# A change to a kernel

A Trainium2 kernel in raw Bass. Each change is traced through the code before it is run; then its result is given, and at the end why.

## The inputs

From the reference program:

~~~python
D_MODEL = 1024
BATCH = 1
SEQ = 256
DEPTH = 1
N_META = 16
CHUNK = 128
Q_BLOCK = 128
PAD = CHUNK - N_META
D_SSD = 2 * D_MODEL
SSD_HEAD_DIM = 64
H_SSD = D_SSD // SSD_HEAD_DIM
SSD_GROUPS = 4
D_STATE = 128
CONV_K = 4
CONV_DIM = D_SSD + 2 * SSD_GROUPS * D_STATE
H_ATT = 16
ATT_HEAD_DIM = 64
D_ATT = H_ATT * ATT_HEAD_DIM
N_COLS = D_SSD + CONV_DIM + H_SSD + D_ATT + 3 * D_ATT + H_ATT + 2 * D_MODEL
EPS = 1e-6
DEPTH_2 = 2
CONV_CH = 512
N_HEADS = 8
HEAD_DIM = 64
ATTN_CH = N_HEADS * HEAD_DIM
D_MIX = CONV_CH + ATTN_CH
D_IN = 2 * CONV_CH + 3 * ATTN_CH
CONV_K_2 = 31
GRID_W = 64
WIN_R = 8
WIN_C = 16
Q_CB = 16
N_CB = GRID_W // Q_CB
BAND_C = Q_CB + WIN_C
D_FF = 2816
N_EXPERTS = 8
TOP_K = 2
D_FF_EXPERT = 3584
MOE_BLK = 128
N_DENSE = (DEPTH_2 + 1) // 2
N_MOE = DEPTH_2 // 2
D_PLE = 256
LN_EPS = 1e-5
DEEPNORM_ALPHA = (2.0 * DEPTH_2) ** 0.25
DEEPNORM_BETA = (8.0 * DEPTH_2) ** -0.25
_drawn_inputs = setup_inputs
def setup_inputs(seed=0):
    out = dict(first_inputs(seed))
    for name, value in second_inputs(seed + 1).items():
        if name != "x":
            out[name + "_2"] = value
    return out
def setup_inputs(seed=0):
    import zlib
    import numpy as np
    out = dict(_drawn_inputs(seed))
    spreads = {}
    factors = {'b_in_2': 5.729,
     'conv_b_2': 5.953,
     'conv_ln_g_2': 7.331,
     'conv_ln_b_2': 14.11,
     'rpb_2': 64.0,
     'ple_gate_b_2': 25.535,
     'b_out_2': 3.403}
    for name, (base, spread) in spreads.items():
        noise = np.random.default_rng([zlib.crc32(name.encode()), seed]).standard_normal(out[name].shape)
        drawn = base * np.exp(spread * noise) if base else spread * noise
        out[name] = __import__('jax').numpy.asarray(drawn.astype(out[name].dtype))
    for name, factor in factors.items():
        out[name] = (out[name] * factor).astype(out[name].dtype)
    return out
~~~

## The kernel

This version passes the check below. Parts that the changes do not touch are left out, as marked.

~~~python
from contextlib import ExitStack
import numpy as np
import concourse.bass as bass
from concourse import mybir
ALU = mybir.AluOpType
ACT = mybir.ActivationFunctionType
AX = mybir.AxisListType
F32 = mybir.dt.float32
I32 = mybir.dt.int32
F32R = mybir.dt.float32r
P = 128
D = 1024
KT = D // P
SEQ, META = 256, 16
# ... lines 15 to 20 left out
H_ATT = 16
# ... lines 22 to 24 left out
D_FF, D_FFE, N_EXP, D_PLE = 2816, 3584, 8, 256
FF_TILES = D_FF // P
FF_STEPS = FF_TILES // 2
E_STEPS = D_FFE // 512
# ... lines 29 to 32 left out
HALF, QUARTER = P // 2, P // 4
HEAVY_RANKS, SMALL_RANKS, MAX_TRIPS = (1, 2, 0), (4, 3, 5, 6), 6
N_SMALL = len(SMALL_RANKS)
TILED = tuple(2 if rank == 3 else 4 for rank in SMALL_RANKS)
MID_STEPS, HEAVY_STEPS, SMALL_STEPS = 2 * E_STEPS, 3 * E_STEPS, N_SMALL * E_STEPS
LATE_RING, LATE_HI, LOOK = 9, 4, 3
TRIP = LATE_RING * -(-E_CHUNKS // LATE_RING)
ROW_64, ROW_3, ROW_QUARTERS, SPARE_ROW = 3 * P, 3 * P + HALF, 4 * P, 4 * P + 3 * QUARTER
# ... lines 41 to 48 stand in the diff
XBC_CHUNKS, Z_FIRST, GATE_FIRST, WPS_FIRST = 12, 12, 20, 24
L1_FIRST, L1_SPLIT = 32, 20
WPA_FIRST, WO_FIRST = 52, 56
XBC_HI_SLOTS, L1_HI_SLOTS = 3, 2
# ... lines 53 to 59 stand in the diff
LAYER_CHUNKS, CONV_AT, MIX_AT, GATE_AT = 21, 10, 13, 17
SHIFTS, TAP_STEPS = 4, 8
STACK_W = SEQ + 4 * (TAP_STEPS - 1)
UP_W = 288
FF_ORDER = [c for s in range(FF_STEPS) for c in [("w1", s), ("w3", s)] + ([("w2", s - 1)] if s else [])]
# ... lines 65 to 67 left out
LAYER_FIRST = (L1_CHUNKS, L1_CHUNKS + LAYER_CHUNKS + 3 * FF_STEPS)
FF_FIRST = L1_CHUNKS + LAYER_CHUNKS
FIRST_SLOT = N_DENSE % RING
# ... lines 71 to 77 stand in the diff
V_TAP, TAPS = V_RT + KT * N_EXP, 32
V_SM = V_TAP + 2 * TAPS
V_ALL = V_SM + KT * 48
# ... lines 81 to 98 left out
def _merged_order():
    small = []
# ... lines 101 to 105 left out
    heavy = []
# ... lines 107 to 113 left out
    order, small, ahead = [], iter(small), 0
# ... lines 115 to 129 left out
ORDER = _merged_order()
AT = {part: m for m, part in enumerate(ORDER)}
STATIC = len(ORDER)
TURN_AT = [AT["small", t, 3] + 1 for t in range(SMALL_STEPS)]
HEAVY_TURN_AT = [AT["heavy", u + 1, 0] if u < MID_STEPS else AT["heavy", u, 3] + 2 for u in range(HEAVY_STEPS)]
GATHERS = ((ROW_QUARTERS, P), (0, P), (ROW_64, P), (2 * P, P))
# ... lines 136 to 139 left out
def _hi_slots():
    used, slots = [-1, -2, -3, -3], {}
    for m in HEAVY:
# ... lines 143 to 145 left out
        else:
            s = min((0, 2), key=lambda n: max(used[n:n + 2]))
# ... lines 148 to 160 stand in the diff
def in_expert(j, c):
    return (4 + 6 * (j - 1) + c if j else c) if c < 4 else min(4 + 6 * j + c, E_CHUNKS - 6 + c)
# ... lines 163 to 193 left out
class Count:
    def __init__(self, sem, base=0):
        self.sem, self.n, self.base = sem, 0, base
    def on(self, ins, by=1):
        ins.then_inc(self.sem, by)
        self.n += by
# ... lines 200 to 206 stand in the diff
            return ctx.enter_context(nc.semaphore(name))
        def count(name):
# ... lines 209 to 211 left out
        cst = sb("cst", [P, C_ALL])
        vec_at = -(-nc.sbuf_base // 32) * 32
        vec = sb("vec", [P, V_ALL])
        sr = sb("sr", [P, R_ALL])
        row_at = -(-nc.sbuf_base // 32) * 32
        row = sb("row", [P, 6, D])
        bvr_at = -(-nc.sbuf_base // 32) * 32
        bvr = sb("bvr", [P, 2, 512])
# ... lines 220 to 235 left out
        pair_room = sb("pair_room", [P, 2 * P])
        picked = sb("picked", [P, 2 * H_ATT], F32R)
        ncR = sb("ncR", [P, L], F32R)
        ncT = ncR[:, :].bitcast(F32)
# ... lines 240 to 249 left out
        vix = sb("vix", [P, 2])
        g12 = sb("g12", [P, 2, 2])
# ... lines 252 to 261 stand in the diff
        plan_i = sb("plan_i", [P, ID_TRIPS + 1], I32)
        arena_at = -(-nc.sbuf_base // 32) * 32
        arena = sb("arena", [P, 27840])
        def at(off, *shape):
            n = int(np.prod(shape))
            v = arena[:, off:off + n]
            if len(shape) == 2:
                return v.rearrange("p (a b) -> p a b", a=shape[0])
            return v
# ... lines 271 to 290 left out
        cc, rdiag = at(9792, 4, SEQ), at(24064, 2, P)
        k2, q2, v2 = at(10816, 4, SEQ), at(11840, N_HEADS, SEQ), at(26624, 2, 512)
        sc2, p2T, o2 = at(13888, 3, SEQ), at(14656, 2, SEQ), at(15168, 2, 512)
        tb = at(16384, N_HEADS, 6 * GRID_W)
# ... lines 295 to 302 stand in the diff
        quarters_x, halves_x = at(1024, KT, P), at(0, KT, P)
        loop_x, squared = at(2560, KT, HALF), at(8448, 2, D)
        hT_small = [bvr[:, n, 0:SEQ] for n in range(2)]
        hT_64 = at(20736, 2, P)
# ... lines 307 to 352 left out
        ident = cst[:, C_ID:C_ID + P]
# ... lines 354 to 358 left out
        iota = cst[:, C_IOTA:C_IOTA + P]
# ... lines 360 to 368 left out
        ps = [ctx.enter_context(nc.psum_tensor(f"bank{b}", [P, 512], F32)) for b in range(8)]
        def many(ap, n, axis=-1):
            axis = axis % (len(ap.shape) + 1)
            a = ap.unsqueeze(axis)
            shape = list(a.shape)
            shape[axis] = n
            return a.to_broadcast(shape)
        TILE_COLS = [slice(META, META + P), slice(META + P, L), slice(0, META)]
# ... lines 377 to 384 stand in the diff
            sem("tb_in"), sem("pT_in"), sem("ident_stk_in"), sem("values_in"), sem("stored"))
        act, dve = count("act_step"), count("dve_step")
        S = {n: count(n) for n in (
# ... lines 388 to 394 left out
            "ln_done hT_ps hT_done p_ps p_act p_dve dw_ps conv_ready vv_ps vv_done cn_done cq_done cv_ps "
# ... lines 396 to 402 stand in the diff
            if isinstance(value, int):
                assert value >= 0
                if value == 0:
                    return
            eng.wait_ge(S[name].sem, value + S[name].base)
# ... lines 408 to 425 left out
        def late_count(m):
            k, first = m // LATE_RING, PLACE_ORDER[m % LATE_RING]
# ... lines 428 to 449 left out
        def _(sp):
            sp.dma_start(h[:, 0, :], x[0:P, :]).then_inc(ld_x, 16)
            sp.dma_start(h[:, 1, :], x[P:2 * P, :]).then_inc(x_in, 16)
            sp.dma_start(ring[:, 0, :], w_dense[0]).then_inc(ready[0], 16)
            sp.wait_ge(ld_vec, 16)
            sp.wait_ge(ld_cst, 16)
# ... lines 456 to 471 left out
            wait(sp, "router_done", 1)
# ... lines 473 to 490 left out
            wait(sp, "router_done", 2)
            trips = sp.value_load(plan_i[0:1, ID_TRIPS:ID_TRIPS + 1], min_val=1, max_val=MAX_TRIPS)
            with sp.Fori(0, trips) as t:
                e = sp.value_load(plan_i[0:1, bass.ds(t, 1)], min_val=0, max_val=N_EXP - 1)
                for c in range(E_CHUNKS):
                    sp.wait_ge(chunks_used.sem, t * TRIP + (N_DENSE + STATIC - LATE_RING + c + 1))
# ... lines 497 to 505 left out
        def _(pool):
            def load_row(name, index, turn=0):
                s = ROWS_OF[name]
                pool.dma_start(row[:, s, :], rows[index:index + 1, :].to_broadcast([P, D])).then_inc(row_in[s], 16)
# ... lines 510 to 517 left out
            pool.dma_start(bvr[:, :, :], bv.to_broadcast([P, 2, 512])).then_inc(values_in, 16)
# ... lines 519 to 548 left out
            pool.wait_ge(chunks_used.sem, L1_FIRST)
# ... lines 550 to 558 stand in the diff
                pool.dma_start(vm_spread[16 * e:16 * e + META, :, HD * e:HD * e + HD],
# ... lines 560 to 569 left out
            def residual(i):
                pool.wait_ge(row_in[ROWS_OF["b_out"]], 16 * (i + 2) - 16)
                for j in range(2):
                    S["ple_done"].on(pool.tensor_scalar(pre[j], h[:, j, :], ALPHA, None, ALU.mult))
                    pool.wait_ge(S["ple_done"].sem, S["ple_done"].n)
                    S["ple_done"].on(pool.tensor_tensor(pre[j], pre[j], row[:, ROWS_OF["b_out"], :], ALU.add))
            def embed(i):
                for j in range(2):
                    wait(pool, "ple_act", 8 * i + 4 + 2 * j + 2)
                    if i:
                        pool.wait_ge(chunks_used.sem, N_DENSE + EMBED_AT[3 * j])
                    S["ple_done"].on(pool.tensor_tensor(fe[:, j, :], fe[:, j, :], ppx[:, j, :], ALU.mult))
                    if i:
                        pool.wait_ge(chunks_used.sem, N_DENSE + EMBED_AT[3 * j + 1])
                    pool.wait_ge(S["ple_done"].sem, S["ple_done"].n)
                    S["ple_done"].on(pool.tensor_scalar(ppx[:, j, :], h[:, j, :], ALPHA, None, ALU.mult))
                    if i:
                        pool.wait_ge(chunks_used.sem, N_DENSE + EMBED_AT[3 * j + 2])
                    pool.wait_ge(S["ple_done"].sem, S["ple_done"].n)
                    S["ple_done"].on(pool.tensor_tensor(fe[:, j, :], fe[:, j, :], ppx[:, j, :], ALU.add))
            for i in range(2):
# ... lines 591 to 601 left out
                pool.dma_start(tb, tbias[i]).then_inc(tb_in, 16)
# ... lines 603 to 617 left out
                embed(i)
# ... lines 619 to 654 stand in the diff
        def _(pe):
# ... lines 656 to 682 left out
            def split_l1(k):
                c = taken[0]
                if c:
                    wait(pe, "w_lo", c + 2)
                return split_chunk(c, l1_hi(c), k)
            def split_features(n_tiles, bank, cols, free, done, after=None):
                for f in range(n_tiles):
# ... lines 690 to 692 left out
                    t, cs = slice((f % 2) * P, (f % 2 + 1) * P), slice(*cols)
                    if taken[0] == 1:
                        wait(pe, "w_hi", f + 1)
# ... lines 696 to 699 left out
                        wait(pe, "w_lo", f + 1)
                        for k in range(KT):
                            ins = mm(out_, wr[:, k, t], uTh[:, k, cs], start=False, stop=k == KT - 1,
                                     skip_group_check=True)
# ... lines 704 to 753 left out
            for n, t in enumerate((0, 2, 1)):
                wait(pe, "hn_ready", n + 1)
                for k in range(KT):
                    rows = hn[:, t, k * P:(k + 1) * P] if t < 2 else hnm[0:META, k * P:(k + 1) * P]
# ... lines 758 to 781 left out
            def cumulate():
# ... lines 783 to 788 left out
                pe.matmul(ps[6][0:META, 64:96], triu[0:META, 0:META], ad[2], start=True, stop=True,
                          skip_group_check=True)
                pe.matmul(ps[6][:, 96:128], ones[0:META, :], ad[2], start=True, stop=True, skip_group_check=True)
                pe.matmul(ps[6][:, 128:160], ones, ad[0], start=True, stop=True, skip_group_check=True)
                for j in range(2):
                    pe.matmul(ps[7][0:H_SSD, P * j:P * j + P], ad[j], triu, start=True, stop=True,
                              skip_group_check=True)
# ... lines 796 to 1068 left out
            def layer(i):
# ... lines 1070 to 1256 left out
                wait(pe, "places", 1)
# ... lines 1258 to 1267 left out
            for m, (kind, s) in enumerate(FF_ORDER):
                assert taken[0] == FF_FIRST + m
                wait(pe, "w_lo", FF_RESTS + m + 1)
# ... lines 1271 to 1294 left out
                else:
                    bank, free, done = (0, "f_sl", "f1_ps") if kind == "w1" else (2, "f_hid", "f3_ps")
# ... lines 1297 to 1307 left out
            def late_split(m, k):
                wait(pe, "w_lo", MOE_RESTS + HEAVY_NO[m] + 1)
# ... lines 1310 to 1313 left out
            def half_columns(n, width):
                return slice(n * width, (n + 1) * width)
            def tiled_product(n_tiles, out_, x, w, start, stop):
                rows_, width = P // n_tiles, w.shape[1] // n_tiles
                for n in range(n_tiles):
                    ins = mm(out_[rows_ * n:rows_ * n + rows_, :], x, w[:, half_columns(n, width)], start=start, stop=stop,
                             skip_group_check=True)
                return ins
            def gather_list(width):
                for k in range(KT):
                    bank, at_ = (6 + k // 4, k % 4 * P) if width == P else (6, k * HALF)
# ... lines 1325 to 1348 left out
            def static_small(m, t, c):
# ... lines 1350 to 1355 left out
                        wait(pe, "p_xa", EVICTED[l])
                elif c == 4:
# ... lines 1358 to 1363 stand in the diff
                else:
                    small_second(TILED[l], hT_small[t % 2], late_whole(m, 2), j, c - 4)
            def heavy_first(m, u, c):
                d = u - MID_STEPS
                if c == 0:
                    wait(pe, "b_sl", u)
                    if u % E_STEPS == 0 and d < 0:
                        wait(pe, "m_xgv", 2 * (u // E_STEPS) + 2)
                    if d == 0:
# ... lines 1373 to 1378 stand in the diff
                    wait(pe, "b_lo", u)
                x = (xgT, xgR) if d < 0 else big_x
# ... lines 1381 to 1392 left out
            def heavy_second(m, u, half):
                (e, j), d = divmod(u, E_STEPS), u - MID_STEPS
                if half == 0:
                    wait(pe, "b_lo", u + 1)
# ... lines 1397 to 1402 stand in the diff
                    for c in range(2):
                        cs = half_columns(c, 512)
                        ins = split_product(ps[2 + c][:, :], (hidE[:, 2 * half + k, :], hidR[:, 2 * half + k, :]),
                                            (wh[:, k, cs], wr[:, k, cs]), first and k == 0, last and k == 1)
# ... lines 1407 to 1414 left out
            def turn_heavy(u):
                wait(pe, "b_hid", u + 1)
                for b in range(4):
                    ins = pe.transpose(ps[1][:, b * P:(b + 1) * P], hid[:, b * P:(b + 1) * P], ident)
                S["b_tr"].on(ins)
                if u >= MID_STEPS:
                    wait(pe, "b_hid64", u - MID_STEPS + 1)
# ... lines 1422 to 1427 stand in the diff
                elif c < 4:
                    heavy_first(m, step, c)
                else:
                    heavy_second(m, step, c - 4)
# ... lines 1432 to 1435 left out
                if m in GATHER_AT:
                    g = GATHER_AT.index(m)
                    wait(pe, "x_sel", g + 1)
# ... lines 1439 to 1444 left out
                    else:
                        wait(pe, "places", 3)
                    gather_list(GATHERS[g][1])
# ... lines 1448 to 1456 stand in the diff
            wait(pe, "b_hT64", E_STEPS)
# ... lines 1458 to 1463 stand in the diff
                        wait(pe, "s_hT", step)
                        if j == 0:
                            wait(pe, "p_xa", t + (EVICTED[1] + 1))
                    elif c == 4:
                        wait(pe, "s_hT", step + 1)
                        if j == 0:
                            wait(pe, "s_y", t + (N_SMALL + 1))
# ... lines 1471 to 1476 left out
                    if (j, c) == (0, 3):
# ... lines 1478 to 1489 stand in the diff
            def fin(ins):
                act.on(ins)
                a.wait_ge(act.sem, act.n)
            a.dma_start(hm[0:META, :], meta).then_inc(ld_meta, 16)
            a.dma_start(ident, consts[:, C_ID:C_ID + P]).then_inc(ident_stk_in, 16)
            a.dma_start(vec[:, :], vecs).then_inc(ld_vec, 16)
            a.dma_start(cst[:, C_TO:C_ALL], consts[:, C_TO:C_ALL]).then_inc(ld_cst, 16)
            a.dma_start(sr[:, :], srow.to_broadcast([P, R_ALL])).then_inc(ld_small, 16)
            a.wait_ge(dve.sem, 1)
            a.activation(sp2[:, 0, 0:1], neg_half[:, :], ACT.Square)
            for n, t in enumerate((2, 0, 1)):
                a.wait_ge((ld_x, x_in, ld_meta)[t], 16)
# ... lines 1502 to 1506 left out
            a.wait_ge(ld_vec, 16)
# ... lines 1508 to 1513 left out
            def round_l1(c):
                first, slots = (0, XBC_HI_SLOTS) if c < Z_FIRST else (Z_FIRST, L1_HI_SLOTS)
# ... lines 1516 to 1527 left out
            a.wait_ge(ld_small, 16)
# ... lines 1529 to 1888 left out
            wait(a, "m_g", 1)
# ... lines 1890 to 1896 left out
            wait(a, "m_xgv", 2)
            def finished(kind, step, c):
                a.wait_ge(chunks_used.sem, N_DENSE + AT[kind, step, c] + 1)
# ... lines 1900 to 1921 left out
            def copy_list(g):
                wait(a, "p_g", g + 1)
                name, x = (("p_xa", quarters_x), ("b_xa", big_x[0]), ("p_xa", halves_x))[g]
                for n in range(2):
                    S[name].on(a.activation(x[:, 4 * n:4 * n + 4, :], ps[6 + n][:, :].rearrange("p (k n) -> p k n", k=4),
# ... lines 1927 to 1934 stand in the diff
                    if m == AT["small", t, 3] + 1:
                        finished("small", t, 3)
                        silu_small(t, TILED[t // E_STEPS])
# ... lines 1938 to 1965 left out
            wait(a, "router_done", 2)
            trips = a.value_load(plan_i[0:1, ID_TRIPS:ID_TRIPS + 1], min_val=1, max_val=MAX_TRIPS)
            with a.Fori(0, trips) as t:
                wait(a, "p_g", t + (len(GATHERS) + 1))
                S["p_xa"].on(a.activation(loop_x, ps[6][:, :].rearrange("p (k n) -> p k n", k=KT), ACT.Copy))
                for j in range(E_STEPS):
                    step = t * E_STEPS + (SMALL_STEPS + j)
                    a.wait_ge(chunks_used.sem, t * TRIP + (N_DENSE + STATIC + LOOP_AT[j, 3] + 1))
# ... lines 1974 to 1980 stand in the diff
                S["squares"].on(a.activation(squared[:, j, :], fe[:, j, :], ACT.Square, bias=nmax[:, j:j + 1],
                                             accum_out=ss[:, j:j + 1]))
        @block.vector
        def _(v):
            def fin(ins):
                dve.on(ins)
                v.wait_ge(dve.sem, dve.n)
# ... lines 1988 to 2006 left out
            v.wait_ge(ld_vec, 16)
            def rest_dense(c, hi, n_rounded):
                wait(v, "w_hi", n_rounded)
                s = c % RING
                S["w_lo"].on(v.tensor_tensor(wrest[:, s, :], ring[:, s, :], hi.bitcast(F32), ALU.subtract))
# ... lines 2012 to 2018 stand in the diff
            S["small_split"].on(v.tensor_tensor(wsm_lo[:, :, :], vec[:, V_SM:V_SM + KT * 48].rearrange("p (k n) -> p k n", k=KT),
                                                wsm_hi[:, :, :].bitcast(F32), ALU.subtract))
# ... lines 2021 to 2024 left out
            for f in range(2):
                wait(v, "w_hi", f + 1)
                S["w_lo"].on(v.tensor_tensor(feature(wrest[:, 0, :], f), feature(ring[:, 0, :], f),
                                             feature(l1_hi(0), f).bitcast(F32), ALU.subtract))
            v.wait_ge(ld_small, 16)
# ... lines 2030 to 2098 left out
                S["m_ready"].on(v.tensor_tensor(d3, d3, many(ps[2][:, j * P:(j + 1) * P], GH, 1), ALU.mult))
# ... lines 2100 to 2267 left out
                S["w_lo"].on(v.tensor_tensor(pTR[:, :, :], pTs[:, :, :], pTH[:, :, :].bitcast(F32), ALU.subtract))
# ... lines 2269 to 2490 left out
                    S["w_lo"].on(v.tensor_tensor(wrest[:, last, x], ring[:, last, x], hi[:, x], ALU.subtract))
# ... lines 2492 to 2528 left out
                S["w_lo"].on(v.tensor_tensor(late_rest(n), late_raw(n), late_hi(n).bitcast(F32), ALU.subtract))
# ... lines 2530 to 2552 left out
            S["router_done"].on(v.tensor_copy(plan_i[:, ID_RANK:ID_TRIPS], id_of[:, 0:N_EXP - 1]))
# ... lines 2554 to 2556 left out
            def last_norm(g, b):
# ... lines 2558 to 2565 left out
                    S["sums_in"].on(v.tensor_scalar(nmax[:, t:t + 1], rs[:, 2 * t:2 * t + 1], -1.0 / D, None, ALU.mult))
                def spread(t):
                    wait(v, "squares", t + 1)
# ... lines 2569 to 2583 left out
            def rest_gathered(i, bank):
                for b in range(2):
                    x = slice(4 * b, 4 * b + 4)
                    wait(v, "m_xga", 2 * i + b + 1)
                    S["m_xgv"].on(v.tensor_tensor(xgR[:, x, :],
                                                  ps[bank + b][:, :].rearrange("p (k n) -> p k n", k=4), xgT[:, x, :].bitcast(F32),
                                                  ALU.subtract))
# ... lines 2591 to 2635 left out
            def choose(g):
                first, width = GATHERS[g]
                if g:
                    wait(v, "p_g", g)
                else:
                    wait(v, "m_g", 1)
# ... lines 2642 to 2649 left out
            def list_loop():
# ... lines 2651 to 2662 left out
                S["router_done"].on(v.tensor_copy(plan_i[:, ID_TRIPS:ID_TRIPS + 1], n_over[:, :]))
            choose(0)
            def combination():
                wait(v, "r_e", 1)
# ... lines 2667 to 2686 stand in the diff
                wait(v, "s_sl", t + 1)
                wait(v, "s_tr", t)
# ... lines 2689 to 2699 left out
            def rest_hid(u):
                wait(v, "b_hi", u + 1)
                S["b_lo"].on(v.tensor_tensor(hidR[:, :, :], ps[1][:, :].rearrange("p (k n) -> p k n", k=4),
# ... lines 2703 to 2710 stand in the diff
                for c in range(2):
                    S["b_y"].on(v.tensor_copy(y_big[:, 512 * c:512 * c + 512], ps[2 + c][:, :]))
                wait(v, "ple_done", 20)
                S["b_whole"].on(v.tensor_copy(y_64, ps[7][:, :]))
            for m in range(STATIC + 1):
# ... lines 2716 to 2718 left out
                for u in range(HEAVY_STEPS):
                    if m == AT["heavy", u, 3] + 1:
                        gate_heavy(u)
                        if u >= MID_STEPS:
                            gate_64(u - MID_STEPS)
                    if m == HEAVY_TURN_AT[u] + 1:
                        rest_hid(u)
# ... lines 2726 to 2733 stand in the diff
                        wait(v, "b_xa", n + 1)
# ... lines 2735 to 2745 left out
                if b in HEAVY_NO and b >= AHEAD:
                    wait(v, "w_hi", MOE_ROUNDED + HEAVY_NO[b] + 1)
                    S["w_lo"].on(v.tensor_tensor(late_rest(b), late_raw(b), late_hi(b).bitcast(F32), ALU.subtract))
# ... lines 2749 to 2753 left out
                if m == CHOSEN_AT:
# ... lines 2755 to 2791 stand in the diff
    n = w.shape[1] // 256
# ... lines 2793 to 2814 left out
def _constants():
# ... lines 2816 to 2821 left out
    c[:, C_NEG:C_NEG + P] = np.where(t[None, :] > t[:, None], NEG, 0.0)
# ... lines 2823 to 2828 stand in the diff
    return c
def _bias_layout(rpb):
# ... lines 2831 to 2835 left out
    parts = []
# ... lines 2837 to 2842 left out
def _lay_out(i):
# ... lines 2844 to 2859 left out
    for n in range(2):
# ... lines 2861 to 2865 left out
        if n == 0:
            w1, w3, w2 = _features(f("ffn_w1_2")[0]), _features(f("ffn_w3_2")[0]), _rows(f("ffn_w2_2")[0])
            parts = {"w1": w1, "w3": w3, "w2": w2}
# ... lines 2869 to 2884 left out
    small = np.concatenate([dt, fr], axis=1)
# ... lines 2886 to 2890 left out
    rows = [f("gate_bias")[0, :D], f("gate_bias")[0, D:], f("norm_post")[0], f("ln_in_g_2"), f("ln_in_b_2")]
# ... lines 2892 to 2915 left out
~~~

## The check

Each version is built for the chip and then run in the instruction-level simulator with its race detector on. The run must end, and the outputs must be finite and agree with the reference within bounds. A version can fail by a data race, a semaphore race, a deadlock, NaN or inf, wrong values, a read of memory that it has not written, or a refusal by the build. The simulator fills memory that was never written with NaN and refuses most reads of bytes that still belong to an earlier tile. The race detector takes semaphore waits and drains, with what follows from them, as order. Queue order serves between TensorE's matmuls and transposes, except in the row-tile case below; on another engine it does not order a compute instruction's write after an earlier compute instruction's read, whatever the distance. It also counts as data races, when nothing orders them, two engines on one PSUM bank and 32-partition quadrant, reads included; two matmuls from different row tiles of one tiling mode into one bank and quadrant; and two Pool instructions in which different Q7 cores both read or both write the same 16 partitions, the cores being counted from each operand's start partition. A wait on an engine's compute instruction covers its earlier compute instructions. Most reads of SBUF or PSUM bytes last written under another tensor's name are refused, padding included.

## Change 1, to the kernel above

~~~diff
--- before.py
+++ after.py
@@ -41,8 +41,6 @@
 EXTRA_ROW = SPARE_ROW + HALF
 FIRST_ROW = tuple(ROW_3 if rank == 3 else ROW_QUARTERS + QUARTER * (rank - 4) for rank in SMALL_RANKS)
 ID_LOOP, ID_RANK, ID_TRIPS = 0, MAX_TRIPS, MAX_TRIPS + N_EXP - 1
-Y_ROWS = EXTRA_ROW + (MAX_TRIPS - 1) * HALF
-ZEROED = 16 * ((Y_ROWS - SPARE_ROW) // P)
 HI_SLOTS = 6
 FF_HI_SLOTS = 3
 FF_EARLY, FF_LO_EARLY = 3, 2
@@ -53,7 +51,7 @@
 L1_SPLITS = 61
 START_FILL = 12
 AHEAD = 4
-EMBED_AT = (78, 86, 94, 102, 110, 117)
+EMBED_AT = (66, 74, 82, 90, 98, 105)
 LISTED_AT, CHOSEN_AT, PLACES_AT = 24, 30, 36
 FIRST_LOAD, HEAVY_LOAD, BIG_LOAD, SMALL_LOAD, PACE = 36, 30, 49, {2: 20, 4: 12}, 24
 PROJ_CHUNKS, MIX_CHUNKS, GATE_CHUNKS, ROW_CHUNKS = 11, 4, 4, 4
@@ -71,7 +69,8 @@
 PLACE_ORDER = (0, 1, 6, 7, 2, 3, 4, 5, 8)
 C_ID, C_TO, C_ST, C_NEG, C_IOTA, C_WIN, C_TOM = 0, 128, 384, 512, 640, 768, 832
 C_PAIR = C_TOM + L
-C_ALL = C_PAIR + 2 * H_ATT
+C_ROW = C_PAIR + 2 * H_ATT
+C_ALL = C_ROW + 3
 V_PRE, V_CW, V_CB, V_SN, V_L = 0, 8, 104, 128, 144
 VL_BG, VL_BA, VL_BK, VL_BQ, VL_CB, VL_G, VL_B, VL_N = 0, 4, 8, 12, 16, 20, 24, 28
 V_RT = V_L + 2 * VL_N
@@ -148,13 +147,22 @@
             slots[m], used[s:s + 2] = (s, max(used[s:s + 2]) + 1), [m, m]
     return slots
 HI_SLOT = _hi_slots()
-Y_DONE = sorted([(AT["heavy", E_STEPS * e + E_STEPS - 1, 5], "heavy", e) for e in range(3)]
-                + [(AT["small", E_STEPS * l + E_STEPS - 1, 5], "small", l) for l in range(N_SMALL)])
-Y_PARTS = [TILED[n] if kind == "small" else 3 if n == 2 else 1 for _, kind, n in Y_DONE]
-Y_STORES = sum(Y_PARTS)
-def stored_by(kind, n):
-    k = [part[1:] for part in Y_DONE].index((kind, n))
-    return ZEROED + 16 * sum(Y_PARTS[:k + 1])
+def _last(kind, n):
+    return AT[kind, E_STEPS * n + E_STEPS - 1, 5]
+BIG_DONE = _last("heavy", 2)
+COMBINED = (("heavy", 0, EMBED_AT[-1] + 4, (EMBED_AT[-1] + 5, EMBED_AT[-1] + 9)),
+            ("small", 0, _last("small", 0) - 2, (_last("small", 0) + 2, _last("small", 0) + 4)),
+            ("heavy", 1, _last("heavy", 1) - 2, (_last("heavy", 1) + 4, _last("heavy", 1) + 8)),
+            ("small", 1, _last("small", 1) - 4, tuple(_last("small", 1) + 1 + r for r in range(4))),
+            ("small", 2, _last("small", 2) - 4, tuple(_last("small", 2) + 1 + r for r in range(4))))
+ROUNDS = [(m, kind, n, r, len(at)) for kind, n, _, at in COMBINED for r, m in enumerate(at)]
+assert [part[0] for part in ROUNDS] == sorted(part[0] for part in ROUNDS)
+assert _last("heavy", 0) < ROUNDS[0][0] and ROUNDS[3][0] + 1 < AT["heavy", MID_STEPS, 0]
+assert ROUNDS[5][0] < AT["heavy", MID_STEPS, 4] and ROUNDS[9][0] < AT["small", 2 * E_STEPS, 4]
+assert ROUNDS[13][0] < AT["small", 3 * E_STEPS, 4] and BIG_DONE + 3 < STATIC
+N_ROUNDS, N_PICKED = len(ROUNDS), len(COMBINED)
+def rounds_of(kind, n):
+    return 1 + max(k for k, part in enumerate(ROUNDS) if part[1:3] == (kind, n))
 LOOP_ORDER = [part for j in range(E_STEPS) for part in [(j, c) for c in range(4)] + ([(j - 1, 4), (j - 1, 5)] if j else [])]
 LOOP_ORDER += [(E_STEPS - 1, 4), (E_STEPS - 1, 5)]
 LOOP_AT = {part: n for n, part in enumerate(LOOP_ORDER)}
@@ -200,7 +208,6 @@
         return ins
 def build(nc, x, meta, consts, vecs, srow, rows, bv, tbias, pT, w_dense, w_moe, out):
     with ExitStack() as ctx:
-        y_rows = nc.dram_tensor("y_rows", (Y_ROWS, D), F32).ap()
         def sb(name, shape, dt=F32):
             return ctx.enter_context(nc.sbuf_tensor(name, shape, dt))
         def sem(name):
@@ -252,10 +259,7 @@
         asg = sb("asg", [P, 2, N_EXP])
         posm = sb("posm", [P, 2, N_EXP])
         dest = sb("dest", [P, 4])
-        from_i = sb("from_i", [P, 4], I32)
-        in_last = sb("in_last", [P, 4])
-        limit = sb("limit", [P, 2])
-        weight = sb("weight", [P, 4])
+        row_id = sb("row_id", [P, N_PICKED + 4])
         first_pos = sb("first_pos", [P, 2, 2])
         in_list = sb("in_list", [P, 4])
         n_over = sb("n_over", [P, 1])
@@ -295,8 +299,9 @@
         pTs, fe, ppx = at(19456, 2, SEQ), at(22016, 2, D), at(24576, 2, D)
         slf, hidf = at(8192, 2, SEQ), at(8704, 2, SEQ)
         sle, hid, ysb = at(5120, 512), at(5632, 512), at(6656, D)
-        sel, selg, selT = at(7680, 2, P), at(7936, 2, P), at(8192, 2, P)
-        yg = (at(0, D), at(1024, D), at(24576, D), at(4096, D))
+        sel, selT, second_T = at(7680, 2, P), (at(7936, SEQ), at(8192, SEQ)), at(24576, SEQ)
+        all_dest = (bvr[:, 0, SEQ:2 * SEQ], bvr[:, 1, SEQ:2 * SEQ])
+        all_gate = (pair_room[:, 0:SEQ], vec[:, V_SM:V_SM + SEQ])
         sl_small, hid_small = at(21760, SEQ), at(20992, SEQ)
         sl_64, hid_64 = at(21248, SEQ), at(21504, SEQ)
         y_big, y_small, y_64 = at(3072, D), at(2048, 512), at(26112, 512)
@@ -377,8 +382,8 @@
         TILE_ROWS = [P, P, META]
         ready = [sem(f"ready{s}") for s in range(RING)]
         chunks_used = count("chunks_used")
-        ld_x, ld_meta, ld_cst, ld_vec, ld_small, x_in, moe_dma = (sem(n) for n in (
-            "ld_x", "ld_meta", "ld_cst", "ld_vec", "ld_small", "x_in", "moe_dma"))
+        ld_x, ld_meta, ld_cst, ld_vec, ld_small, x_in = (sem(n) for n in (
+            "ld_x", "ld_meta", "ld_cst", "ld_vec", "ld_small", "x_in"))
         row_in = [sem(f"row_in{s}") for s in range(6)]
         rows_used = count("rows_used")
         tb_in, pT_in, ident_stk_in, values_in, stored = (
@@ -396,7 +401,7 @@
             "cat_done cat_lo s_ps s_in s_exp t_ps t_done a_ps a_ready aT_ps aT_done mix_ps mix_done "
             "pg_ps pg_in ple_act pp_ps ple_done f1_ps f3_ps f_sl f_hid f_out "
             "pow_in pow_done rl_ps r_top r_e place_ps router_done "
-            "sums_in squares w_hi w_lo places m_g m_xga m_xgv m_ya m_yv m_cb m_fe y_kept x_sel x_run"
+            "sums_in squares w_hi w_lo places m_g m_xga m_xgv m_ya m_yv m_cb c_sel c_ps c_add f_sel x_sel x_run"
         ).split()}
         S.update({n: Count(S[old].sem, total) for n, (old, total) in SECOND_USE.items()})
         def wait(eng, name, value):
@@ -550,9 +555,6 @@
             for n, name in enumerate(("norm_post", "ln_in_g", "ln_in_b")):
                 load_row(name, 2 + n)
             load_row("ln2_b", 5 + 5)
-            for n in range(SPARE_ROW, Y_ROWS, P):
-                pool.dma_start(y_rows[n:n + P, :].rearrange("(p a) (c n) -> p (a c) n", p=64, n=SEQ),
-                               many(ncT[64:128, 0:SEQ], 8, 1)).then_inc(moe_dma, 16)
             wait(pool, "v_done", 6)
             by_head = "p (n e c) -> p n e c"
             for e in range(8):
@@ -619,36 +621,6 @@
                 if i == 0:
                     for j in range(2):
                         power(rstd[:, j:j + 1], 1)
-            def keep_tiled(first, y, n):
-                for c in range(n):
-                    cs, rs_ = slice(D // n * c, D // n * (c + 1)), slice(P // n * c, P // n * (c + 1))
-                    pool.dma_start(y_rows[bass.ds(first, P // n), cs], y[rs_, 0:D // n]).then_inc(moe_dma, 16)
-            for _, kind, n in Y_DONE:
-                if kind == "small":
-                    wait(pool, "s_y", n + 1)
-                    keep_tiled(FIRST_ROW[n], y_small, TILED[n])
-                elif n < 2:
-                    wait(pool, "m_ya", n + 1)
-                    wait(pool, "m_yv", n + 1)
-                    pool.dma_start(y_rows[(n + 1) * P:(n + 2) * P, :], ysb).then_inc(moe_dma, 16)
-                else:
-                    wait(pool, "b_y", 2)
-                    pool.dma_start(y_rows[0:P, :], y_big).then_inc(moe_dma, 16)
-                    wait(pool, "b_whole", 1)
-                    keep_tiled(ROW_64, y_64, 2)
-                pool.wait_ge(moe_dma, stored_by(kind, n))
-            wait(pool, "places", 2)
-            wait(pool, "router_done", 2)
-            trips = pool.value_load(plan_i[0:1, ID_TRIPS:ID_TRIPS + 1], min_val=1, max_val=MAX_TRIPS)
-            with pool.Fori(0, trips) as t:
-                wait(pool, "s_y", t + (N_SMALL + 1))
-                keep_tiled(t * HALF + SPARE_ROW, y_small, 2)
-                pool.wait_ge(moe_dma, t * 32 + (ZEROED + 16 * (Y_STORES + 2)))
-                S["y_kept"].on(pool.nop())
-                for n in range(4):
-                    pool.indirect_dma_start(yg[n], None, y_rows, bass.IndirectOffsetOnAxis(from_i[:, n:n + 1], 0)) \
-                        .then_inc(tb_in, 16)
-                pool.wait_ge(tb_in, t * 64 + (32 + 64))
             for j in range(2):
                 power(rstd[:, j:j + 1], 1)
         @block.tensor
@@ -1358,6 +1330,8 @@
                     wait(pe, "s_hT", t + 1)
                     if j == 0:
                         wait(pe, "s_y", l)
+                        if l > 1:
+                            wait(pe, "c_add", rounds_of("small", l - 1))
                 wait_late(pe, m)
                 if c < 4:
                     small_first(TILED[l], lambda kk: small_x(l, kk), late_whole(m, 4), c)
@@ -1373,6 +1347,7 @@
                         wait(pe, "b_xa", 2)
                         wait(pe, "b_xv", 2)
                         wait(pe, "places", 3)
+                        wait(pe, "c_add", rounds_of("small", 0))
                     elif d > 0:
                         wait(pe, "b_hT64", d)
                 elif c == 2:
@@ -1397,6 +1372,8 @@
                     if j == 0:
                         wait(pe, "m_ya", e)
                         wait(pe, "m_yv", e)
+                        if e == 2:
+                            wait(pe, "c_add", rounds_of("heavy", 1))
                 wh, wr = late_split(m, 2)
                 first, last = j == 0 and half == 0, j == E_STEPS - 1 and half == 1
                 for k in range(2):
@@ -1422,6 +1399,55 @@
                     for b in range(2):
                         ins = pe.transpose(ps[6][:, b * P:(b + 1) * P], hid_64[:, b * P:(b + 1) * P], ident)
                     S["b_tr64"].on(ins)
+            def combine(bank, n_tiles, picks, y, t, c, start, stop):
+                tokens = slice(t * P, (t + 1) * P)
+                if n_tiles == 1:
+                    return pe.matmul(bank[:, :], picks[:, tokens], y[:, half_columns(c, 512)], start=start, stop=stop,
+                                     skip_group_check=True)
+                if n_tiles == 2:
+                    rows_ = half_columns(c, HALF)
+                    return pe.matmul(bank[:, :], picks[rows_, tokens], y[rows_, :], start=start, stop=stop,
+                                     skip_group_check=True)
+                for n in range(2):
+                    rows_ = half_columns(2 * c + n, QUARTER)
+                    ins = pe.matmul(bank[:, half_columns(n, SEQ)], picks[rows_, tokens], y[rows_, 0:SEQ], start=start,
+                                    stop=stop, skip_group_check=True)
+                return ins
+            def combine_round(k):
+                _, kind, n, r, rounds = ROUNDS[k]
+                number = [part[0:2] for part in COMBINED].index((kind, n))
+                wait(pe, "c_sel", number + 1)
+                wait(pe, "c_add", k if r or k == 2 else 0)
+                if kind == "heavy":
+                    wait(pe, "m_ya", n + 1)
+                    wait(pe, "m_yv", n + 1)
+                else:
+                    wait(pe, "s_y", n + 1)
+                n_tiles, y = (1, ysb) if kind == "heavy" else (TILED[n], y_small)
+                if rounds == 2:
+                    first = 2 if (kind, n) == ("heavy", 1) else 6
+                    for c in range(2):
+                        ins = combine(ps[first + c], n_tiles, selT[number % 2], y, r, c, True, True)
+                else:
+                    ins = combine(ps[5], n_tiles, selT[number % 2], y, r // 2, r % 2, True, True)
+                S["c_ps"].on(ins)
+            def combine_big():
+                wait(pe, "b_y", 2)
+                wait(pe, "c_sel", N_PICKED + 1)
+                for q in range(4):
+                    ins = combine(ps[q], 1, selT[N_PICKED % 2], y_big, q // 2, q % 2, True, False)
+                S["c_ps"].on(ins)
+            def combine_64():
+                wait(pe, "b_whole", 1)
+                wait(pe, "c_sel", N_PICKED + 2)
+                for q in range(4):
+                    combine(ps[q], 2, selT[(N_PICKED + 1) % 2], y_64, q // 2, q % 2, False, False)
+            def combine_last():
+                wait(pe, "s_y", N_SMALL)
+                wait(pe, "c_sel", N_PICKED + 3)
+                for q in range(4):
+                    ins = combine(ps[q], TILED[-1], selT[N_PICKED % 2], y_small, q // 2, q % 2, False, True)
+                S["c_ps"].on(ins)
             for m, (kind, step, c) in enumerate(ORDER):
                 if kind == "small":
                     static_small(m, step, c)
@@ -1448,9 +1474,19 @@
                 if m == PLACES_AT:
                     wait(pe, "places", 2)
                     wait(pe, "p_xa", EVICTED[1])
-                    for t in range(2):
-                        ins = pe.transpose(ps[6][:, t * P:(t + 1) * P], selg[:, t, :], ident)
+                    for b, columns in enumerate((dest[:, :], g12[:, :, :].rearrange("p t j -> p (t j)"))):
+                        for n in range(4):
+                            ins = pe.matmul(ps[6 + b][:, n * P:(n + 1) * P], columns[:, n:n + 1].to_broadcast([P, P]), ident,
+                                            start=True, stop=True, skip_group_check=True)
                     S["place_ps"].on(ins)
+                for k, part in enumerate(ROUNDS):
+                    if m == part[0]:
+                        combine_round(k)
+                if m == BIG_DONE + 2:
+                    combine_big()
+                if m == BIG_DONE + 3:
+                    combine_64()
+            combine_last()
             assert over[0] == 0
             wait(pe, "router_done", 2)
             trips = pe.value_load(plan_i[0:1, ID_TRIPS:ID_TRIPS + 1], min_val=1, max_val=MAX_TRIPS)
@@ -1458,6 +1494,12 @@
             with pe.Fori(0, trips) as t:
                 wait(pe, "x_sel", t + (len(GATHERS) + 1))
                 gather_list(HALF)
+                wait(pe, "s_y", t + (N_SMALL + 1))
+                wait(pe, "c_sel", t + (N_PICKED + 4))
+                wait(pe, "c_add", t + (N_ROUNDS + 1))
+                for q in range(4):
+                    ins = combine(ps[q], 2, selT[0], y_small, q // 2, q % 2, True, True)
+                S["c_ps"].on(ins)
                 for n, (j, c) in enumerate(LOOP_ORDER):
                     step = t * E_STEPS + (SMALL_STEPS + j)
                     if c == 0:
@@ -1478,12 +1520,10 @@
                         turn_small(step, 2)
                     elif c == 4 and j + 1 < E_STEPS:
                         turn_small(step + 1, 2)
-            wait(pe, "b_y", 2)
             wait(pe, "s_ya", 1)
+            wait(pe, "f_sel", 1)
             for q in range(4):
-                t, c = divmod(q, 2)
-                rows_ = slice(HALF * c, HALF * c + HALF)
-                S["m_cb"].on(pe.matmul(ps[q][:, :], selT[rows_, t, :], y_small[rows_, :], start=True, stop=True))
+                S["m_cb"].on(combine(ps[q], 2, selT[0], y_small, q // 2, q % 2, True, True))
             assert taken[0] == N_DENSE
         @block.scalar
         def _(a):
@@ -1927,8 +1967,7 @@
                                             ACT.Copy))
             def keep_mid(e):
                 finished("heavy", E_STEPS * e + E_STEPS - 1, 5)
-                if e:
-                    a.wait_ge(moe_dma, stored_by("heavy", 0))
+                wait(a, "c_ps", rounds_of("heavy", 0) if e else 0)
                 S["m_ya"].on(a.activation(ysb[:, 0:512], ps[2][:, :], ACT.Copy))
             for m in range(STATIC + 1):
                 for t in range(SMALL_STEPS):
@@ -1974,7 +2013,7 @@
                     silu_small(step, 2)
                     copy_small(step, 2, hT_small[j % 2])
             a.wait_ge(chunks_used.sem, trips * TRIP + (N_DENSE + STATIC))
-            a.wait_ge(moe_dma, trips * 32 + (ZEROED + 16 * Y_STORES))
+            a.wait_ge(S["c_ps"].sem, trips + (N_ROUNDS + 2))
             S["s_ya"].on(a.activation(y_small, ps[5][:, :], ACT.Copy))
             for j in range(2):
                 a.wait_ge(S["sums_in"].sem, j + 1)
@@ -2012,7 +2051,7 @@
             def rest_l1(c):
                 rest_dense(c, l1_hi(c), c + 2)
             v.wait_ge(ld_cst, 16)
-            v.tensor_copy(picked[:, :], cst[:, C_PAIR:C_ALL])
+            v.tensor_copy(picked[:, :], cst[:, C_PAIR:C_ROW])
             S["mask_ready"].on(v.tensor_copy(future_r[:, :], neg_future))
             S["mask_ready"].on(v.tensor_copy(ident_r[:, :], ident))
             wait(v, "small_split", 1)
@@ -2667,20 +2706,34 @@
                 fin(v.tensor_scalar(g12[:, 0, :], g12[:, 1, :], 1.0, None, ALU.add))
                 fin(v.reciprocal(g12[:, 0, :], g12[:, 0, :]))
                 fin(v.tensor_tensor(g12[:, 1, :], g12[:, 1, :], g12[:, 0, :], ALU.mult))
-                v.tensor_scalar(limit[:, 0:1], n_over[:, :], float(HALF), float(EXTRA_ROW - HALF), ALU.mult, ALU.add)
-                fin(v.tensor_scalar(limit[:, 1:2], n_over[:, :], float(HALF), float(EXTRA_ROW - HALF - 1), ALU.mult, ALU.add))
-                v.tensor_scalar(from_i[:, :], dest[:, :], limit[:, 1:2], None, ALU.min)
-                fin(v.tensor_scalar(weight[:, :], dest[:, :], limit[:, 0:1], None, ALU.is_lt))
-                v.tensor_tensor(weight[:, :], weight[:, :], g12[:, :, :].rearrange("p t j -> p (t j)"), ALU.mult)
-                fin(v.tensor_scalar(in_last[:, :], dest[:, :], limit[:, 0:1], None, ALU.subtract))
-                io64 = many(iota[:, 0:HALF], 2, 1)
-                for j in range(2):
-                    v.tensor_scalar(selg[:, j, :].rearrange("p (a n) -> p a n", a=2), io64, in_last[:, j:j + 1],
-                                    g12[:, 0, j:j + 1], ALU.is_equal, ALU.mult)
-                    ins = v.tensor_scalar(selT[:, j, :].rearrange("p (a n) -> p a n", a=2), io64, in_last[:, 2 + j:3 + j],
-                                          g12[:, 1, j:j + 1], ALU.is_equal, ALU.mult)
-                fin(ins)
-                S["places"].on(v.tensor_tensor(selg[:, :, :], selg[:, :, :], selT[:, :, :], ALU.add))
+                firsts = [(0, (n + 1) * P) if kind == "heavy" else (TILED[n] // 2, FIRST_ROW[n]) for kind, n, _, _ in COMBINED]
+                firsts += [(0, 0), (1, ROW_64), (TILED[-1] // 2, FIRST_ROW[-1]), (1, EXTRA_ROW - 2 * HALF)]
+                for n, (kind, first) in enumerate(firsts):
+                    ins = v.tensor_scalar(row_id[:, n:n + 1], cst[:, C_ROW + kind:C_ROW + kind + 1], float(first), None, ALU.add)
+                S["places"].on(ins)
+            def pick(n, id_at, step):
+                step(v.scalar_tensor_tensor(second_T, all_dest[1], row_id[:, id_at:id_at + 1], all_gate[1],
+                                            ALU.is_equal, ALU.mult))
+                step(v.scalar_tensor_tensor(selT[n], all_dest[0], row_id[:, id_at:id_at + 1], all_gate[0],
+                                            ALU.is_equal, ALU.mult))
+                return v.tensor_tensor(selT[n], selT[n], second_T, ALU.add)
+            def pick_static(number):
+                v.wait_ge(S["c_sel"].sem, number) if number else wait(v, "ple_done", 20)
+                S["c_sel"].on(pick(number % 2, number, fin))
+            def add_rows(bank, t, c):
+                cs = slice(512 * c, 512 * c + 512)
+                return v.tensor_tensor(fe[:, t, cs], fe[:, t, cs], bank[:, :], ALU.add)
+            def add_round(k):
+                _, kind, n, r, rounds = ROUNDS[k]
+                wait(v, "c_ps", k + 1)
+                wait(v, "c_add", k)
+                if rounds == 2:
+                    first = 2 if (kind, n) == ("heavy", 1) else 6
+                    for c in range(2):
+                        ins = add_rows(ps[first + c], r, c)
+                else:
+                    ins = add_rows(ps[5], r // 2, r % 2)
+                S["c_add"].on(ins)
             def finished(kind, step, c):
                 v.wait_ge(chunks_used.sem, N_DENSE + AT[kind, step, c] + 1)
             def gate_small(t, n):
@@ -2703,8 +2756,6 @@
                                              hidE[:, :, :].bitcast(F32), ALU.subtract))
             def keep_mid(e):
                 finished("heavy", E_STEPS * e + E_STEPS - 1, 5)
-                if e:
-                    v.wait_ge(moe_dma, stored_by("heavy", 0))
                 S["m_yv"].on(v.tensor_copy(ysb[:, 512:1024], ps[3][:, :]))
             def keep_big():
                 finished("heavy", HEAVY_STEPS - 1, 5)
@@ -2726,8 +2777,6 @@
                 for l in range(N_SMALL):
                     if m == AT["small", E_STEPS * l + E_STEPS - 1, 5] + 1:
                         finished("small", E_STEPS * l + E_STEPS - 1, 5)
-                        if l:
-                            v.wait_ge(moe_dma, stored_by("small", l - 1))
                         S["s_y"].on(v.tensor_copy(y_small[:, 0:D // TILED[l]], ps[5][:, 0:D // TILED[l]]))
                 if m == GATHER_AT[1] + 1:
                     for n in range(2):
@@ -2755,37 +2804,65 @@
                     combination()
                 if m == PLACES_AT + 1:
                     wait(v, "place_ps", 2)
-                    S["places"].on(v.tensor_copy(selT[:, :, :], ps[6][:, 0:2 * P].rearrange("p (j n) -> p j n", j=2)))
+                    for t in range(2):
+                        v.tensor_copy(all_dest[t], ps[6][:, t * SEQ:(t + 1) * SEQ])
+                        ins = v.tensor_copy(all_gate[t], ps[7][:, t * SEQ:(t + 1) * SEQ])
+                    S["places"].on(ins)
                 if m == GATHER_AT[-1] + 1:
                     wait(v, "x_sel", len(GATHERS))
                     fin(v.tensor_scalar(in_list[:, :], dest[:, :], -float(EXTRA_ROW - HALF), None, ALU.add))
+                for number, part in enumerate(COMBINED):
+                    if m == part[2]:
+                        if number == 0:
+                            v.wait_ge(S["places"].sem, 3)
+                        pick_static(number)
+                for k, part in enumerate(ROUNDS):
+                    if m == part[0] + 1:
+                        add_round(k)
+                if m == BIG_DONE - 1:
+                    pick_static(N_PICKED)
+                    pick_static(N_PICKED + 1)
+                if m == BIG_DONE + 4:
+                    wait(v, "c_ps", N_ROUNDS + 1)
+                    pick_static(N_PICKED + 2)
+            wait(v, "c_ps", N_ROUNDS + 2)
+            wait(v, "c_add", N_ROUNDS)
+            for q in range(4):
+                ins = add_rows(ps[q], q // 2, q % 2)
+            S["c_add"].on(ins)
+            loop_row = row_id[:, N_PICKED + 3:N_PICKED + 4]
             v.wait_ge(S["router_done"].sem, 2)
             trips = v.value_load(plan_i[0:1, ID_TRIPS:ID_TRIPS + 1], min_val=1, max_val=MAX_TRIPS)
             with v.Fori(0, trips) as t:
                 S["x_run"].on(v.tensor_scalar(in_list[:, :], in_list[:, :], -float(HALF), None, ALU.add))
+                S["x_run"].on(v.tensor_scalar(loop_row, loop_row, float(HALF), None, ALU.add))
                 wait(v, "p_g", t + len(GATHERS))
-                wait(v, "x_run", t * 2 + 1)
+                wait(v, "x_run", t * 5 + 2)
                 for j in range(2):
                     ins = v.tensor_scalar(sel[:, j, 0:HALF], iota[:, 0:HALF], in_list[:, j:j + 1], None, ALU.is_equal)
                 S["x_run"].on(ins)
-                wait(v, "x_run", t * 2 + 2)
+                wait(v, "x_run", t * 5 + 3)
                 for j in range(2):
                     ins = v.scalar_tensor_tensor(sel[:, j, 0:HALF], iota[:, 0:HALF], in_list[:, 2 + j:3 + j],
                                                  sel[:, j, 0:HALF], ALU.is_equal, ALU.add)
                 S["x_sel"].on(ins)
                 v.wait_ge(chunks_used.sem, t * TRIP + (N_DENSE + STATIC))
-                v.wait_ge(moe_dma, t * 32 + (ZEROED + 16 * Y_STORES))
                 S["s_y"].on(v.tensor_copy(y_small, ps[5][:, :]))
+                wait(v, "c_sel", t + (N_PICKED + 3))
+                S["x_run"].on(v.scalar_tensor_tensor(second_T, all_dest[1], loop_row, all_gate[1], ALU.is_equal, ALU.mult))
+                S["x_run"].on(v.scalar_tensor_tensor(selT[0], all_dest[0], loop_row, all_gate[0], ALU.is_equal, ALU.mult))
+                wait(v, "x_run", t * 5 + 5)
+                S["c_sel"].on(v.tensor_tensor(selT[0], selT[0], second_T, ALU.add))
+                wait(v, "c_ps", t + (N_ROUNDS + 3))
+                wait(v, "c_add", t + (N_ROUNDS + 1))
+                for q in range(4):
+                    ins = add_rows(ps[q], q // 2, q % 2)
+                S["c_add"].on(ins)
                 for j in range(E_STEPS):
                     gate_small(t * E_STEPS + (SMALL_STEPS + j), 2)
-            wait(v, "ple_done", 20)
-            v.wait_ge(tb_in, trips * 64 + 32)
-            for q in range(4):
-                if q >= 2:
-                    v.wait_ge(S["m_fe"].sem, q - 1)
-                S["m_fe"].on(v.scalar_tensor_tensor(fe[:, q % 2, :], yg[q], weight[:, q:q + 1], fe[:, q % 2, :],
-                                                    ALU.mult, ALU.add))
-            v.wait_ge(S["m_fe"].sem, 4)
+            v.wait_ge(S["c_add"].sem, trips + (N_ROUNDS + 1))
+            fin(v.tensor_scalar(loop_row, loop_row, float(HALF), None, ALU.add))
+            S["f_sel"].on(pick(0, N_PICKED + 3, fin))
             last_norm(row_of("ln2_g", 3), row_of("ln2_b", 2))
         assert all(S[old].n == total for old, total in SECOND_USE.values())
 def _features(w):
@@ -2823,6 +2900,8 @@
     c[:, C_IOTA:C_IOTA + P] = t[None, :]
     c[:META, C_TOM:C_TOM + META] = t[:META, None] <= t[None, :META]
     c[:META, C_TOM + META:C_PAIR] = 1.0
+    for n, rows in enumerate((P, HALF, QUARTER)):
+        c[:, C_ROW + n] = t % rows
     for m in range(H_ATT):
         c[[2 * m, 32 + 2 * m, 65 + 2 * m, 97 + 2 * m], C_PAIR + m] = 1.0
         c[[m, 32 + m], C_PAIR + H_ATT + m] = 1.0
~~~

### Trace

1. Hunks in order.
- Constants: `Y_ROWS`, `ZEROED` go; `EMBED_AT` moves earlier (last 105); `C_ROW` adds 3 columns to `cst`.
- `Y_DONE`/`stored_by` replaced by `COMBINED`, `ROUNDS`, `rounds_of`, four asserts.
- `y_rows`, `moe_dma` removed; `row_id` [P, 9] replaces four small tensors.
- Views: `selT` = arena 7936..8191 and 8192..8447, `second_T` = 24576..24831, `all_dest` in `bvr`, `all_gate` in `pair_room` and `vec`.
- Semaphores `c_sel c_ps c_add f_sel` added.
- Pool: zeroing, stores, gather loop removed.
- PE: `c_add` waits; `combine*` matmuls into banks 0-3, 5, 6, 7; broadcast matmuls into banks 6, 7 at `PLACES_AT`; loop combine; final combine.
- ACT: `keep_mid` and `s_ya` wait on `c_ps`.
- DVE: `pick`, `add_round`, copies to `all_dest`/`all_gate`, loop picks and adds, `f_sel`.
- Host: `C_ROW` columns hold `t % rows`.

2. Round numbers. `ROUNDS` has 2+2+2+4+4 = 14 entries: k=0,1 heavy 0 (m=110, 114), k=2,3 small 0, k=4,5 heavy 1, k=6..9 small 1, k=10..13 small 2. `rounds_of`: heavy 0 = 2, small 0 = 4, heavy 1 = 6, small 1 = 10, small 2 = 14. `N_PICKED` = 5, `row_id` has 9 columns and `firsts` has 5+4 = 9 entries. `TILED` for ranks (4,3,5,6) is (4,2,4,4): small 0 has 4 tiles with 2 rounds, small 1 has 2 tiles with 4 rounds. The asserts need `AT`, whose lines are left out.

3. Counts. `c_ps`: 14 rounds, `combine_big` 15, `combine_last` 16, loop trip t gives 17+t; DVE waits `N_ROUNDS + 1`, `+ 2`, `t + N_ROUNDS + 3`, which agree. `c_sel`: static picks 1..8, loop 9+t; PE waits `t + (N_PICKED + 4)` = 9+t. `c_add`: 14, then 15, loop 16+t. `x_run`: 2+1+2 = 5 per trip, waits 5t+2, 5t+3, 5t+5. No count is unreachable.

4. Does `combine` put two row tiles into one bank and quadrant? For `n_tiles` 4 the loop is `rows_ = half_columns(2 * c + n, QUARTER)` and the output `bank[:, half_columns(n, SEQ)]`. With c=0: n=0 reads partitions 0..31 of `picks` and `y` and writes columns 0..255 of the bank; n=1 reads partitions 32..63 and writes columns 256..511 of the same bank. `picks[rows_, tokens]` has 128 columns, so each output covers all 128 partitions, all four quadrants. The Trainium skill, "TensorE: Matmul & The Clock Gate", states that the row position of a tile follows the start partition of the operands, so these are row tiles 0 and 32 of one 32-row tiling. No wait or drain stands between the two `pe.matmul` calls: only the last carries `S["c_ps"].on(ins)`. The Trainium skill, "PSUM — Partial Sum Buffer", states that different row tiles may not access one bank at once and that software must synchronise them; disjoint columns do not help. The check counts this pair as a data race.

5. When is it reached? `combine_round(2)` is ("small", 0, r=0): `n_tiles` = `TILED[0]` = 4, `rounds == 2`, `first` = 6. c=0 writes `ps[6]` from rows 0..31 and 32..63; c=1 writes `ps[7]` from rows 64..95 and 96..127. This is static code, run on every schedule. It recurs at k=3, at k=10..13 in `ps[5]`, and in `combine_last` with `TILED[-1]` = 4 in banks 0-3.

6. The 2-tile form by contrast. One matmul per bank: in the loop q=0 uses rows 0..63 into `ps[0]`, q=1 rows 64..127 into `ps[1]`. At k=6..9 `ps[5]` alternates row tiles, but rounds with r>0 wait `c_add` ≥ k, which follows `c_ps` k through `add_round`. That form is ordered.

7. Values of the 4-tile form. Both matmuls have `start=True`; the second clears bits, not data, and nothing accumulates later in rounds 2, 3. In banks 0-3 `combine_big` starts; `combine_64` and `combine_last` add on set bits. `row_id` kind index `TILED // 2` gives 2 (t % 32) for 4 tiles, 1 (t % 64) for 2 tiles, matching `C_ROW`. The arithmetic holds.

8. Anything earlier, at m=36? `columns[:, n:n + 1].to_broadcast([P, P])` against `ident` gives out[m, n] = `dest[n]`, fp32 on both sides, full 128 rows, four 128-column slices per bank. Columns 0..255 hold first choices, 256..511 second choices, as `all_dest[t]` reads them. PE waits `places` 2, now raised by the last `row_id` write, which follows the `g12` writes on DVE. Bank 7's last reader is covered if `EVICTED[1]` counts both halves of `copy_list`; its value is left out. The Trainium skill does not say whether the build accepts a step-0 stationary operand.

9. New names. `all_dest` uses `bvr` columns 256..511; `hT_small` uses 0..255, disjoint. All four views are written at m=37 under their own tensor's name, and the first pick waits `places` 3. `bvr_at`, `vec_at` suggest aliases whose lines are left out. `second_T` overlaps `ppx[:, 0, 0:256]`; pick 0 waits `ple_done` 20, after Pool's last read. The first `add_rows` on `fe` follows that wait on DVE.

10. Rounds 0 and 1. PE waits `c_sel` 1, `m_ya` 1, `m_yv` 1, writes banks 6, 7 with one full-row matmul each; round 1 waits `c_add` 1; round 2 waits `c_add` 2 through `k == 2`. Whether the last gather's readers of banks 6, 7 are ordered before m=110 rests on left-out lines.

11. Removed waits and neighbours. DVE's `keep_mid(1)` overwrites `ysb[:, 512:1024]` after `add_round(1)` waited `c_ps` 2; ACT waits `c_ps` 2 itself. `y_small` for l=1 is rewritten after DVE's wait for `c_ps` 4, provided small 1 ends after round 3. `pick_static(number)` rewrites `second_T` after waiting `c_sel` ≥ number, and `selT[number % 2]` after the adds of list number−2. In the loop the `loop_row` update of trip 1 follows `x_run` 5, covering its readers. The post-loop `pick` follows `c_add` ≥ trips+15. These close on printed lines, apart from positions in `AT`.

12. Weighing. The row-tile pair of steps 4-5 is certain once round 2 is reached. Ahead of it lie only possibilities: a failed assert or refusal of the broadcast operand at build, or an aliased-name read at pick 0; none is shown by printed lines. The forecast is a data race on `ps[6]` in `combine_round(2)`.

Verdict before the run: it fails with a data race (chance of passing: 7 in 100).

### Result

The version failed with a data race.

~~~text
PsumBankConflict: PSUM bank conflict (core 0): PE WRITE(bank6) and the earlier PE WRITE(bank6) both use PSUM bank 6, partitions 0-31, and nothing orders them: the earlier instruction is PE instruction #7232 and engine PE is only synchronized with PE instructions through #7215. PSUM collision: two Tensor Engine matmuls from different row tiles (stationary operands at SBUF partitions 0 and 32, tiling mode 32x128) write the same PSUM bank quadrant (partitions 0-127 and 0-127) without ordering. The PE array runs different row tiles of one tiling mode concurrently; on trn2 this is NRT error 1004 (PSUM_COLLISION) at 4 or more fp32 columns per matmul and silently wrong sums at 1-2 columns.
Prior Instruction I-11627 :  PE Matmult wait:S[m_ready]>=9 out=[dt.float32@bank6_set:[[512, 128], [1, 256]]] in=[dt.float32@arena_set+2048:[[27840, 32], [1, 256]], dt.float32@arena_set+8192:[[27840, 32], [1, 128]]] start_tensor_calc=True stop_tensor_calc=True tile_size=(32, 128) tile_position=(0, 0) 
Current Instruction I-11628 :  PE Matmult out=[dt.float32@bank6_set+256:[[512, 128], [1, 256]]] in=[dt.float32@arena_set+892928:[[27840, 32], [1, 256]], dt.float32@arena_set+899072:[[27840, 32], [1, 128]]] start_tensor_calc=True stop_tensor_calc=True tile_size=(32, 128) tile_position=(32, 0) 
~~~

## Trying a fix

Steps 4 and 5 found this fault. Prior I-11627 and current I-11628 are the n=0 and n=1 matmuls of `combine` in round 2: tile positions (0, 0) and (32, 0), columns 0 and 256 of bank6, and the second carries no wait. Each four-tile pair needs one.

~~~diff
--- before.py
+++ after.py
@@ -402,5 +402,5 @@
             "pg_ps pg_in ple_act pp_ps ple_done f1_ps f3_ps f_sl f_hid f_out "
             "pow_in pow_done rl_ps r_top r_e place_ps router_done "
-            "sums_in squares w_hi w_lo places m_g m_xga m_xgv m_ya m_yv m_cb c_sel c_ps c_add f_sel x_sel x_run"
+            "sums_in squares w_hi w_lo places m_g m_xga m_xgv m_ya m_yv m_cb c_sel c_ps c_add c_tile x_sel x_run"
         ).split()}
         S.update({n: Count(S[old].sem, total) for n, (old, total) in SECOND_USE.items()})
@@ -1411,4 +1411,7 @@
                 for n in range(2):
                     rows_ = half_columns(2 * c + n, QUARTER)
+                    if n:
+                        S["c_tile"].on(ins)
+                        wait(pe, "c_tile", S["c_tile"].n)
                     ins = pe.matmul(bank[:, half_columns(n, SEQ)], picks[rows_, tokens], y[rows_, 0:SEQ], start=start,
                                     stop=stop, skip_group_check=True)
@@ -1522,5 +1525,5 @@
                         turn_small(step + 1, 2)
             wait(pe, "s_ya", 1)
-            wait(pe, "f_sel", 1)
+            pe.wait_ge(S["c_sel"].sem, trips + (N_PICKED + 4))
             for q in range(4):
                 S["m_cb"].on(combine(ps[q], 2, selT[0], y_small, q // 2, q % 2, True, True))
@@ -2863,5 +2866,5 @@
             v.wait_ge(S["c_add"].sem, trips + (N_ROUNDS + 1))
             fin(v.tensor_scalar(loop_row, loop_row, float(HALF), None, ALU.add))
-            S["f_sel"].on(pick(0, N_PICKED + 3, fin))
+            S["c_sel"].on(pick(0, N_PICKED + 3, fin))
             last_norm(row_of("ln2_g", 3), row_of("ln2_b", 2))
         assert all(S[old].n == total for old, total in SECOND_USE.values())
~~~

The second row tile starts only after the first completes, in rounds 2, 3, 10 to 13 and `combine_last`: 12 static increments of `c_tile`. It takes the semaphore of `f_sel`, so their number stays the same; the last pick now raises `c_sel` to 8 + trips + 1, which is the count that PE waits for. The larger risk is a second fault behind this one, in `selT` reuse near `BIG_DONE` or in banks 0 to 3, which rest on left-out lines. Chance of passing: 66 in 100.

The patched version passed the check.

The run confirms that a completion wait inside each four-tile pair clears the conflict; the patched version was not run on a chip. It cures the fault: `c_tile` rises on the first matmul itself. It gives up the overlap of the two row tiles within a pair. Between the second tile of one bank and the first tile of the next bank it puts no wait. Moving the last pick from `f_sel` to `c_sel` passed with it, but no run tested that hunk alone. No other printed branch holds such a pair.

## Why change 1 failed

The deciding rule is the one cited in step 4 from the Trainium skill, "PSUM — Partial Sum Buffer": row tiles of one mode need synchronising within a bank and quadrant, whatever their columns. Before the change the four-tile lists went out through `keep_tiled` by DMA, and the final combination placed one matmul in each bank, so no such pair existed.

A chip would be harmed: error 1004 was measured from 4 fp32 columns per matmul, and these write 256 (chip not run).

The trace in hindsight. Steps 4 and 5 decided it and hold.

Step 11 is false in part: "`selT[number % 2]` after the adds of list number−2" fails for number 7. `pick_static(N_PICKED + 2)` precedes the adds of list 5; `wait(v, "c_ps", N_ROUNDS + 1)`, value 15, orders it after `combine_big`'s reads.

Steps 2, 8, 9, 10 and 11 rested on left-out lines (`AT`, `EVICTED`, aliases). The run reached round 2, so the asserts hold and the build accepts the broadcast operand. The patched version leaves the static and loop picks and the waits of those steps unchanged, and moves only the signal of the last pick to `c_sel`; its pass settles the other doubts for the simulator only.

To carry over. When a change adds matmuls whose operands start at different 32-partition offsets, list the bank and quadrants that each one writes. Where two row tiles of one tiling mode write one bank and quadrant, the first matmul's completion must be ordered before the second matmul, by a wait, a drain or what follows from them, even at disjoint columns.
